# Normalised mixing layer with attention, gated delta and convolution branches, plus feed-forward

A Trainium2 kernel in Tile, and a series of changes to it. Each change is traced through the code, then its result is given.

The kernel normalises 1,024 tokens, projects them into convolution, gated delta and attention branches, joins the branches in an output projection, and then runs a feed-forward layer of 22 blocks, a down projection and a final norm. In the projections and the feed-forward layer each fp32 matmul operand is split into a rounded `F32R` part and a remainder; three matmuls form the product, and the up projection combines seven block products, `p1` to `p7`. Generators for the branches are interleaved by `weave`; the PE keeps program order through `manual_schedule`, while other ready work may be reordered. Buffers are slots of shared tags (`e8` eight, `s2` nine, `cv` four, `wh`, `wl`, `wr` and `at` two each), and PSUM holds two two-bank `mm` tiles and four one-bank `ms` tiles. Semaphores come from the recorded reads and writes of each tile, and DRAM scratch carries results between phases.

## The inputs

The reference program's inputs, by name, type and shape:

~~~text
x: float32 [1, 1024, 1024]
w_norm_mix: float32 [1, 1024]
w_mix_in: float32 [1, 1024, 3592]
w_sconv: float32 [1, 3, 256]
w_gdn_conv: float32 [1, 4, 1536]
gdn_a_log: float32 [1, 4]
gdn_dt_bias: float32 [1, 4]
w_gdn_norm: float32 [1, 128]
w_mix_out: float32 [1, 1024, 1024]
w_norm_ffn: float32 [1, 1024]
w_ffn_up: float32 [1, 1024, 5632]
w_ffn_conv: float32 [1, 3, 5632]
w_ffn_down: float32 [1, 2816, 1024]
w_norm_final: float32 [1024]
~~~

## The kernel

This version passes the check below. Parts that the changes do not touch are left out, as marked.

~~~python
from contextlib import ExitStack
import concourse.bass as bass
import concourse.tile as tile
from concourse import mybir
from concourse._compat import with_exitstack
from concourse.masks import make_identity
F32 = mybir.dt.float32
F32R = mybir.dt.float32r
AF = mybir.ActivationFunctionType
ALU = mybir.AluOpType
PSUM = bass.MemoryType.PSUM
DRAM = bass.MemoryType.DRAM
P = 128
L = 1024
D = 1024
KT = D // P
NB = L // P
GH = 4
SH = 4
FF = 2816
NF = FF // P
EPS = 1e-6
NEG = -1e30
_OFF = dict(scb=0, scc=256, sch=512, gq=768, gk=1280, gv=1792, gz=2304, gab=2816, sq=2824, sk=3080, sv=3336)
CM = [("sq", 0), ("sk", 0), ("gk", 0), ("gk", 1), ("gk", 2), ("gk", 3), ("gq", 0), ("sq", 1), ("sk", 1),
      ("gq", 1), ("gq", 2), ("gq", 3), ("gv", 0), ("gz", 0), ("gv", 1), ("gv", 2),
      ("gz", 1), ("gv", 3), ("gz", 2), ("gz", 3),
      ("scc", 0), ("sch", 0), ("scc", 1), ("sch", 1), ("scb", 0), ("scb", 1)]
C_WN = 0
C_WG = C_WN + KT
C_SC = C_WG + 1
C_GC = C_SC + 2 * 3
C_FC = C_GC + 12 * 4
C_AL = C_FC + 44 * 3
C_DT = C_AL + 4
C_N = C_DT + 4
X_AT = (1, 3, 4, 5)
R_SB0 = (1.323, 7)
R_GATE = (0.111, 8)
R_SB1 = (1.008, 70)
R_DEC = (0.471, 71)
R_P1 = (0.291, 80)
R_INV = (0.532, 110)
R_REST = (1.728, 155)
R_MO = 1.98
LB = 3
LAG = 3
AHEAD = 8
HP = 10
@with_exitstack
def trunk(ctx: ExitStack, tc: tile.TileContext, xT, x, cst, wcm, wsv, wout, wnf, wup, wdn, wfin, out):
    nc = tc.nc
    sb = ctx.enter_context(tc.tile_pool(name="sb", bufs=1))
    dr = ctx.enter_context(tc.tile_pool(name="dr", bufs=1, space=DRAM))
    BUFS = dict(x8=8, e8=8, at=2, cv=4, s2=9, wr=2, wh=2, wl=2)
    def T(shape, dt, tag, name, bufs=None):
        return sb.tile(shape, dt, tag=tag, name=name, bufs=bufs or BUFS.get(tag, 1))
    def x8(shape, name, dt=F32):
        return T(shape, dt, "x8", name)
    def e8(shape, name, dt=F32):
        return T(shape, dt, "e8", name)
    def cv(name, dt=F32, tag="cv"):
        return T([P, 1024], dt, tag, name)
    def s2(name, dt=F32, shape=(P, 520)):
        return T(list(shape), dt, "s2", name)
    def small(shape, name, bufs=1):
        return T(shape, F32, name, name, bufs=bufs)
    def f32(ap):
        return ap.bitcast(F32)
    def copy(out_, in_, scale=None):
        if scale is None:
            nc.scalar.activation(out_, in_, AF.Copy)
        else:
            nc.scalar.activation(out_, in_, AF.Copy, scale=scale)
    def tt(eng, out_, a, b, op):
        eng.tensor_tensor(out_, a, b, op=op)
    def stt(out_, a, s, b, op0, op1):
        nc.vector.scalar_tensor_tensor(out_, a, s, b, op0=op0, op1=op1)
    mul, add, sub = ALU.mult, ALU.add, ALU.subtract
    ck = small([P, C_N], "ck")
    nc.scalar.dma_start(ck, cst)
# ... lines 82 to 93 left out
    kscr = dr.tile([GH, P, L], F32, name="kscr")
    qscr = dr.tile([GH, P, L], F32, name="qscr")
    vscr = dr.tile([GH, P, L], F32, name="vscr")
    zscr = dr.tile([GH, P, L], F32, name="zscr")
    gscr = dr.tile([NB * GH, P], F32, name="gscr")
    yscr = dr.tile([KT, P, L], F32, name="yscr")
    x2scr = dr.tile([NB, P, D], F32, name="x2scr")
    gmid = dr.tile([NF, P, L], F32, name="gmid")
    pp = ctx.enter_context(tc.tile_pool(name="psa", bufs=1, space=PSUM))
    ctx.enter_context(tc.manual_schedule(engines={mybir.EngineType.PE}))
    def mm(name):
        return pp.tile([P, 1024], F32, tag="mm", name=name, bufs=2)
    def ms(name):
        return pp.tile([P, 512], F32, tag="ms", name=name, bufs=4)
    def split_w(raw, shape, name, tags):
        h = T(shape, F32R, tags[0], name + "h")
        l = T(shape, F32R, tags[1], name + "l")
        copy(h, raw)
        tt(nc.gpsimd, l, raw, f32(h), sub)
        return h, l
    def load_w(src, shape, name, tags=("wh", "wl")):
        raw = T(shape, F32, "wr", name)
        nc.sync.dma_start(raw, src)
        return split_w(raw, shape, name, tags)
# ... lines 118 to 121 left out
    def load_xT(k, parts=1):
        raw = cv(f"xT{k}")
        wn = ck[:, C_WN + k:C_WN + k + 1]
        w = L // parts
        for i in range(parts):
            t = slice(i * w, (i + 1) * w)
            nc.sync.dma_start(raw[:, t], xT[k * P:(k + 1) * P, t])
            h, l = xh[k // 2][:, k % 2, t], xl[k // 2][:, k % 2, t]
            copy(h, raw[:, t], scale=wn)
            stt(l, raw[:, t], wn, f32(h), mul, sub)
    def mm_cm(ps, w_h, w_l, k, first, last):
        for th in range(2):
            nc.tensor.matmul(ps[th], lhsT=w_h, rhs=xh[k // 2][:, k % 2, th * 512:(th + 1) * 512], start=first, stop=False)
        for th in range(2):
            nc.tensor.matmul(ps[th], lhsT=w_h, rhs=xl[k // 2][:, k % 2, th * 512:(th + 1) * 512], start=False, stop=False)
        for th in range(2):
            nc.tensor.matmul(ps[th], lhsT=w_l, rhs=xh[k // 2][:, k % 2, th * 512:(th + 1) * 512], start=False, stop=last)
    ssq = small([P, NB], "ssq")
    def load_x(i):
        xt = e8([P, 2, D], f"xs{i}")
        nc.sync.dma_start(xt, x[2 * i * P:(2 * i + 2) * P, :].rearrange("(a p) d -> p a d", p=P))
        return xt
    def square(i, xt):
        for a in range(2):
            nc.scalar.activation(xt[:, a, :], xt[:, a, :], AF.Square, accum_out=ssq[:, 2 * i + a:2 * i + a + 1])
    rstd = small([P, NB], "rstd")
    rb = T([P, L], F32, "rb", "rb")
    def stats():
        nc.scalar.activation(rstd, ssq, AF.Sqrt, bias=eps, scale=1.0 / D)
        nc.vector.reciprocal(rstd, rstd)
        diag = cv("diag")
        for i in range(NB):
            nc.vector.tensor_scalar(diag[:, i * P:(i + 1) * P], ident, rstd[:, i:i + 1], None, op0=mul)
        for th in range(2):
            pr = ms(f"prb{th}")
            nc.tensor.matmul(pr, lhsT=ones, rhs=diag[:, th * 512:(th + 1) * 512], start=True, stop=True)
            copy(rb[:, th * 512:(th + 1) * 512], pr)
    g1 = [mm("pm0"), mm("pm1")]
    g1b = [ms("pm2a"), ms("pm2b")]
    g1ps = [[g1[0][:, 0:512], g1[0][:, 512:1024]], [g1[1][:, 0:512], g1[1][:, 512:1024]], [g1b[0], g1b[1]]]
    xs = None
    for ks in ((0,), (1,), (2, 3), (4, 5), (6, 7)):
        n = len(ks) * P
        w_h, w_l = load_w(wcm[0:3, :, ks[0] * P:ks[0] * P + n].rearrange("t p k -> p t k"), [P, 3, n], f"wf{ks[0]}", ("at", "at") if ks[-1] == KT - 1 else ("wh", "wl"))
        for kk, k in enumerate(ks):
            load_xT(k, 2 if k == 0 else 1)
            if k == KT - 2:
                square(*xs)
            for t in range(3):
                if k == KT - 1 and t == 1:
                    stats()
                mm_cm(g1ps[t], w_h[:, t, kk * P:(kk + 1) * P], w_l[:, t, kk * P:(kk + 1) * P], k, k == 0, k == KT - 1)
            if k in X_AT:
                if xs is not None:
                    square(*xs)
                xs = (X_AT.index(k), load_x(X_AT.index(k)))
    def scaled(ps, name):
        p = cv(name)
        if len(ps) == 1:
            tt(nc.vector, p, ps[0], rb, mul)
        else:
            for th in range(2):
                s = slice(th * 512, (th + 1) * 512)
                tt(nc.vector, p[:, s], ps[th], rb[:, s], mul)
        return p
    def conv(p, name, w, taps):
        acc = cv(name)
        copy(acc, p, scale=w[:, taps - 1:taps])
        for s in range(1, taps):
            stt(acc[:, s:], p[:, :L - s], w[:, taps - 1 - s:taps - s], acc[:, s:], mul, add)
        return acc
    def silu_to(p, sg, dst):
        nc.scalar.activation(sg, p, AF.Sigmoid)
        tt(nc.gpsimd, p, p, sg, mul)
        nc.sync.dma_start(dst, p)
    qa, kk_, ql = {}, {}, e8([P, 2, L], "ql", F32R)
    scp = {}
    def halves(r):
        return slice(64 * r, 64 * r + 64), slice(64 - 64 * r, 128 - 64 * r)
    def epilogue(kind, j, ps):
        n = f"{kind}{j}"
        if kind == "scb":
            a = scp["conv", j]
            tt(nc.vector, a, ps[0], a, mul)
            nc.sync.dma_start(yscr[j], a)
            return
        finish(kind, j, scaled(ps, "p_" + n))
    def finish(kind, j, p):
        n = f"{kind}{j}"
        if kind in ("gq", "gk", "gv"):
            part = ("gq", "gk", "gv").index(kind)
            c0 = C_GC + (part * 4 + j) * 4
            acc = conv(p, "a_" + n, ck[:, c0:c0 + 4], 4)
            silu_to(acc, p, (qscr, kscr, vscr)[part][j])
        elif kind == "gz":
            sg = cv("s_" + n)
            silu_to(p, sg, zscr[j])
        elif kind == "sq":
            q = qa[j] = e8([P, 2, L], "qa" + n, F32R)
            for r in range(2):
                own, oth = halves(r)
                copy(q[own, r, :], p[own])
                copy(q[oth, r, :], p[own])
                tt(nc.gpsimd, ql[own, j, :], p[own], f32(q[own, r, :]), sub)
        elif kind == "sk":
            a = kk_[j] = e8([P, 2, L], "kk" + n, F32R)
            for r in range(2):
                own, oth = halves(r)
                copy(a[own, r, :], p[own])
                tt(nc.vector, a[oth, r, :], p[own], f32(a[own, r, :]), sub)
        elif kind in ("scc", "sch"):
            scp[kind] = p
            if kind == "sch":
                tt(nc.gpsimd, p, p, scp["scc"], mul)
                c0 = C_SC + j * 3
                a = scp["conv", j] = conv(p, "a_" + n, ck[:, c0:c0 + 3], 3)
                tt(nc.gpsimd, a, a, rb, mul)
    wts = {}
    done = set()
    def get_w(idx):
        if idx not in wts:
            kind, j = CM[idx]
            wts[idx] = load_w(wcm[idx], [P, 1024], f"w{kind}{j}")
        return wts[idx]
    def dense(first, last):
        for idx in range(first, last):
            kind, j = CM[idx]
            w_h, w_l = get_w(idx)
            pt = mm(f"pd{idx}")
            for k in range(KT):
                if k == 1 and idx + 1 < len(CM):
                    get_w(idx + 1)
                mm_cm([pt[:, 0:512], pt[:, 512:1024]], w_h[:, k * P:(k + 1) * P], w_l[:, k * P:(k + 1) * P], k, k == 0, k == KT - 1)
                if k == KT - 1:
                    epilogue(kind, j, [pt])
                    done.add(idx)
                yield
    vst = [e8([P, 4, 512], f"vst{i}", F32R) for i in range(2)]
    gab = small([P, NB, 8], "gab")
    def sv_gab():
        ws = [load_w(wsv[:, 4 * c:4 * c + 4, :], [P, 4, 264], f"wsv{c}") for c in range(2)]
        for i in range(0, NB, 2):
            if i % 4 == 0:
                pvs = [mm(f"psv{i}"), mm(f"psv{i + 1}")]
            half = slice((i % 4 // 2) * 512, (i % 4 // 2) * 512 + 512)
            for a, c in ((0, 0), (1, 0), (0, 1), (1, 1)) if i == NB - 2 else ((0, 0), (0, 1), (1, 0), (1, 1)):
                sv_mm(pvs[a][:, half], ws[c], 4 * c, i + a)
                if c == 1:
                    sv_out(pvs[a][:, half], i + a)
# ... lines 271 to 273 left out
    def sv_mm(pv, w, k0, i):
        t = slice(i * P, (i + 1) * P)
        for k in range(k0, k0 + 4):
            w_h, w_l = w[0][:, k % 4, :], w[1][:, k % 4, :]
            h, l = xh[k // 2][:, k % 2, t], xl[k // 2][:, k % 2, t]
            nc.tensor.matmul(pv[:, 0:264], lhsT=h, rhs=w_h, start=k == 0, stop=False)
            nc.tensor.matmul(pv[:, 0:264], lhsT=h, rhs=w_l, start=False, stop=False)
            nc.tensor.matmul(pv[:, 0:264], lhsT=l, rhs=w_h, start=False, stop=k == KT - 1)
    def sv_out(pv, i):
        r = rstd[:, i:i + 1]
        dst = vst[i // 4][:, i % 4, :].rearrange("p (h two d) -> p h two d", h=SH, two=2)
        src = pv[:, 0:256].rearrange("p (h d) -> p h d", h=SH)
        copy(dst[:, :, 0, :], src, scale=r)
        stt(dst[:, :, 1, :], src, r, f32(dst[:, :, 0, :]), mul, sub)
        copy(gab[:, i, :], pv[:, 256:264], scale=r)
    PIECES = []
    for h in range(SH):
        for tb in range(NB):
            hi = (tb + 1) * P
            while hi > 0:
                lo = max(0, hi - 512)
                PIECES.append((h, tb, lo, hi))
                hi = lo
    sbs = {}
    def sb_a(i):
        h, tb, lo, hi = PIECES[i]
        j, r = h // 2, h % 2
        own, _ = halves(r)
        n, w = (tb + 1) * P, hi - lo
        nm = f"{h}_{tb}_{lo}"
        pz = ms("pz" + nm)
        t = slice(tb * P, (tb + 1) * P)
        nc.tensor.matmul(pz[:, 0:w], lhsT=qa[j][:, r, t], rhs=kk_[j][:, r, lo:hi], start=True, stop=False)
        nc.tensor.matmul(pz[:, 0:w], lhsT=ql[own, j, t], rhs=kk_[j][own, r, lo:hi], start=False, stop=True)
        sg, om = s2("sg" + nm), s2("om" + nm)
        nc.scalar.activation(om[:, 0:w], pz[:, 0:w], AF.Sigmoid, scale=-0.125)
        nc.scalar.activation(sg[:, 0:w], pz[:, 0:w], AF.Sigmoid, scale=0.125)
        if hi == n:
            d = slice(w - P, w)
            nc.gpsimd.affine_select(om[:, d], om[:, d], pattern=[[-1, P]], compare_op=ALU.is_gt, fill=1.0, base=0, channel_multiplier=1)
            nc.gpsimd.affine_select(sg[:, d], sg[:, d], pattern=[[-1, P]], compare_op=ALU.is_gt, fill=0.0, base=0, channel_multiplier=1)
            nc.gpsimd.memset(om[:, w:w + 1], 1.0)
            init = 1.0
        else:
            init = sbs[i - 1][1][:, 0:1]
            nc.gpsimd.tensor_copy(om[:, w:w + 1], init)
        nc.vector.tensor_tensor_scan(om[:, 0:w][:, ::-1], om[:, 0:w][:, ::-1], om[:, 0:w][:, ::-1], init, op0=mul, op1=ALU.bypass)
        tt(nc.gpsimd, sg[:, 0:w], sg[:, 0:w], om[:, 1:w + 1], mul)
        sbs[i] = (sg, om)
    def sb_b(i):
        h, tb, lo, hi = PIECES[i]
        nm, w = f"{h}_{tb}_{lo}", hi - lo
        sg = sbs[i][0]
        pa = ms("pa" + nm)
        nb = w // P
        for b in range(nb):
            nc.tensor.transpose(out=pa[:, b * P:(b + 1) * P], in_=sg[:, b * P:(b + 1) * P], identity=ident)
        at = T([P, 4, 2, P], F32R, "at", "at" + nm)
        pav = pa[:, 0:w].rearrange("p (b t) -> p b t", b=nb)
        copy(at[:, 0:nb, 0, :], pav)
        tt(nc.vector, at[:, 0:nb, 1, :], pav, f32(at[:, 0:nb, 0, :]), sub)
        sbs[i] = (at, sbs[i][1])
    def sb_c(i):
        h, tb, lo, hi = PIECES[i]
        j, r = h // 2, h % 2
        own, _ = halves(r)
        n, nb = (tb + 1) * P, (hi - lo) // P
        at = sbs[i][0]
        if hi == n and tb % 2 == 0:
            sbs["po"] = ms(f"po{h}_{tb}")
        po = sbs["po"]
        for b in range(nb):
            s = lo // P + b
            nc.tensor.matmul(po[:, (tb % 2) * 256:(tb % 2) * 256 + 256], lhsT=vst[s // 4][:, s % 4, h * P:(h + 1) * P],
                             rhs=at[:, b, :, :].rearrange("p a t -> p (a t)"),
                             start=hi == n and b == 0, stop=lo == 0 and b == nb - 1)
        if lo == 0 and tb % 2 == 1:
            pv = po.rearrange("p (a two t) -> p a two t", a=2, two=2)
            yb = s2(f"yb{h}_{tb}")[own, 0:256]
            d = yb.rearrange("p (a t) -> p a t", a=2)
            copy(d, pv[0:64, :, 0, :])
            tt(nc.vector, d, pv[0:64, :, 1, :], d, add)
            tt(nc.vector, d, pv[64:128, :, 0, :], d, add)
            tt(nc.vector, d, pv[64:128, :, 1, :], d, add)
            nc.sync.dma_start(yscr[6 + j, own, (tb - 1) * P:(tb + 1) * P], yb)
    def sb_attention(j):
        per = len(PIECES) // 2
        first, last = j * per, (j + 1) * per
        for i in range(first, last + LB + 1):
            if i < last:
                sb_a(i)
            yield
            if first <= i - LB < last:
                sb_b(i - LB)
            yield
            if first <= i - LB - 1 < last:
                sb_c(i - LB - 1)
            yield
# ... lines 372 to 414 left out
    def load_blk(dst, scr, n):
        nc.sync.dma_start(dst, scr[:, :, n * P:(n + 1) * P].rearrange("h p c -> p h c"))
    def v4(t):
        return t[:, 0:512].rearrange("p (h c) -> p h c", h=GH)
    def load_gf(dst, n, m):
        nc.sync.dma_start(dst, gscr[n * GH:(n + m) * GH, :].rearrange("(o h) c -> o (h c)", o=1).broadcast_to([P, m * GH * P]))
    def decay(g, n):
        for h in range(GH):
            stt(g[:, h, :], g[:, h, :], Gc[:, n, h:h + 1], maskadd, sub, ALU.min)
    def bc(ap, m=P):
        return ap.unsqueeze(2).broadcast_to([P, GH, m])
    def decays():
        for n in range(0, NB, 4):
            ut = e8([P, 4, GH, P], f"U{n}")
            U.append(ut)
            load_gf(ut.rearrange("p m h c -> p (m h c)"), n, 4)
            yield
            for m in range(4):
                decay(ut[:, m], n + m)
                yield
            nc.scalar.activation(ut, ut, AF.Exp)
            yield
    def prep1():
        kbs = {}
        def load_k(n):
            kbs[n] = v4(s2(f"kb{n}"))
            load_blk(kbs[n], kscr, n)
# ... lines 442 to 468 left out
    def inverse():
# ... lines 470 to 472 left out
        X = Xf.rearrange("p (i j) -> p i j", i=32)
# ... lines 474 to 490 left out
    QB = [(slice(64 * p, 64 * p + 32), slice(64 * p + 32, 64 * p + 64)) for p in range(2)]
# ... lines 492 to 582 left out
    S = {}
# ... lines 584 to 630 left out
    def post(n):
        s = st[n]
        pt = ms(f"pyt{n}")
        for h in range(GH):
            nc.tensor.transpose(out=pt[:, h * P:(h + 1) * P], in_=s["on"][:, h, :], identity=ident)
        y = v4(s2(f"yg{n}"))
        stt(y, v4(pt), ck[:, C_WG:C_WG + 1], s["zb"], mul, mul)
        done.add(("post", n))
        nc.sync.dma_start(yscr[2:6, :, n * P:(n + 1) * P].rearrange("h p c -> p h c"), y)
    def adv(gen, steps=1):
        for _ in range(steps):
            with tc.high_priority(offset=HP):
                if next(gen, "end") == "end":
                    return False
        return True
    def weave(main, *others):
        credit = [0.0] * len(others)
        for step, _ in enumerate(main):
            for i, (g, rate, first) in enumerate(others):
                credit[i] += rate if step >= first else 0
                while credit[i] >= 1:
                    credit[i] -= 1
                    adv(g)
    def chained(*gens):
        for g in gens:
            yield from g
    def after(ready, gen):
        while not ready():
            yield
        yield from gen
    def mark(what):
        done.add(what)
        yield
    def set_log_exp():
        tc.keep_in_program_order(nc.scalar.preload_act_table_set("natural_log_exp_and_others"))
# ... lines 666 to 695 left out
    def load_wo(k):
        t = x8([P, 2, D], f"wo{k}", F32R)
        h, l = t[:, 0, :], t[:, 1, :]
        raw = T([P, D], F32, "wr", f"wor{k}")
        nc.sync.dma_start(raw, wout[k * P:(k + 1) * P, :])
        copy(h, raw)
        tt(nc.gpsimd if k % 2 else nc.vector, l, raw, f32(h), sub)
        wo[k] = (h, l)
# ... lines 704 to 719 left out
    def finish_early():
        for (kind, j), p in early:
            finish(kind, j, p)
            yield
# ... lines 724 to 737 left out
    def mo_load(n):
# ... lines 739 to 743 left out
        yh = [s2(f"yh{n}{a}", F32R)[:, 0:512].rearrange("p (k t) -> p k t", k=4) for a in range(2)]
        for lo, hi in ((2, 8), (0, 2)) if n == 0 else ((0, 8),):
            nc.sync.dma_start(yr[:, lo:hi, :], yscr[lo:hi, :, n * P:(n + 1) * P].rearrange("k p t -> p k t"))
            for a in range(2):
                b, e = max(lo, 4 * a), min(hi, 4 * a + 4)
                if b < e:
                    h = yh[a][:, b - 4 * a:e - 4 * a, :]
                    copy(h, yr[:, b:e, :])
                    tt(nc.vector, yl[:, b:e, :], yr[:, b:e, :], f32(h), sub)
        nc.sync.dma_start(xr, x[n * P:(n + 1) * P, :])
        mo[n] = (xr, yh, yl, mm(f"pmo{n}"))
    def mo_mm(n, ks):
        xr, yh, yl, po = mo[n]
        for k in ks:
            h, l = yh[k // 4][:, k % 4, :], yl[:, k, :]
            wh_, wl_ = wo[k]
            first, last = k == (2 if n == 0 else 0), k == (1 if n == 0 else KT - 1)
            for c in range(2):
                nc.tensor.matmul(po[:, c * 512:(c + 1) * 512], lhsT=h, rhs=wh_[:, c * 512:(c + 1) * 512], start=first, stop=False)
            for c in range(2):
                nc.tensor.matmul(po[:, c * 512:(c + 1) * 512], lhsT=h, rhs=wl_[:, c * 512:(c + 1) * 512], start=False, stop=False)
            for c in range(2):
                nc.tensor.matmul(po[:, c * 512:(c + 1) * 512], lhsT=l, rhs=wh_[:, c * 512:(c + 1) * 512], start=False, stop=last)
            yield
    HALF = D // 2
    FAC = {}
    H2_TAG = ("wr", "wr", "wh", "wh", "wl", "wl", "at", "at")
    def mo_ep(n):
        xr, _, _, po = mo[n]
        tt(nc.vector, xr, xr, po, add)
        h2 = cv(f"h2{n}", tag=H2_TAG[n])
        q2 = small([P, 1], "q2", bufs=2)
        nc.scalar.activation(h2, xr, AF.Square, accum_out=q2)
        nc.scalar.activation(q2, q2, AF.Sqrt, bias=eps, scale=1.0 / D)
        nc.vector.reciprocal(q2, q2)
        stt(h2, xr, q2, wnb, mul, mul)
        nc.sync.dma_start(x2scr[n], xr)
        mo[n] = h2
    def factor(what, n, src, tile_of):
        if what not in FAC:
            FAC[what] = [tile_of([P, 4, HALF], f"f{what}{a}", F32R) for a in "hl"]
        ph = ms(f"ph{what}{n}")
        for k in range(4):
            nc.tensor.transpose(out=ph[:, k * P:(k + 1) * P], in_=src[:, k * P:(k + 1) * P], identity=ident)
        t = slice(n * P, (n + 1) * P)
        dh, dl = (f[:, :, t] for f in FAC[what])
        phv = ph.rearrange("p (k t) -> p k t", k=4)
        copy(dh, phv)
        tt(nc.vector, dl, phv, f32(dh), sub)
    LO, HI = slice(0, HALF), slice(HALF, D)
    def mo_tr(n):
        h2 = mo[n]
        if n < NB // 2:
            factor("B11", n, h2[:, LO], e8)
            factor("B21", n, h2[:, HI], e8)
            return
        m = n - NB // 2
        h1 = mo[m]
        tt(nc.gpsimd, h1[:, LO], h2[:, LO], h1[:, LO], sub)
        factor("T1", m, h1[:, LO], e8)
        factor("B22", m, h2[:, HI], e8)
        tt(nc.gpsimd, h2[:, LO], h2[:, HI], h2[:, LO], sub)
        tt(nc.gpsimd, h2[:, HI], h2[:, HI], h1[:, LO], sub)
        tt(nc.gpsimd, h1[:, HI], h1[:, HI], h2[:, HI], sub)
    def mo_late(what, last=None):
        for m in range(NB // 2 - 1) if last is None else (last,):
            h1, h2 = mo[m], mo[m + NB // 2]
            factor(what, m, {"T2": h2[:, HI], "T3": h2[:, LO], "T4": h1[:, HI]}[what], x8)
    raws, ops, acc_of = {}, {}, {}
    OP_TAGS = ("s2",) * 4 + ("wh", "wl", "wr") * 2
    n_ops = [0]
    def op_tile(name):
        tag = OP_TAGS[n_ops[0] % len(OP_TAGS)]
        n_ops[0] += 1
        if tag == "s2":
            return [s2(name + a, F32R)[:, 0:HALF] for a in "hl"]
        t = T([P, 2, HALF], F32R, tag, name)
        return [t[:, 0, :], t[:, 1, :]]
    up_tiles = {}
    def up_load(i):
        if i < NF and i not in raws:
            if i == 0:
                raws[i] = [cv(f"wu{i}{a}") for a in range(2)]
            else:
                if not up_tiles:
                    up_tiles["raw"] = x8([P, 2, D], "wu")
                    up_tiles["sum"] = x8([P, 4, HALF], "ws")
                raws[i] = [up_tiles["raw"][:, a, :] for a in range(2)]
            for a in range(2):
                nc.sync.dma_start(raws[i][a], wup[2 * i + a])
    sums = {}
    def up_sum(i, what):
        if i == 0:
            if not sums:
                t = T([P, 2, HALF], F32, "rb", "ws0")
                sums.update({(0, "S1"): t[:, 0, :], (0, "S2"): t[:, 1, :], (0, "S4"): t[:, 0, :], (0, "S3"): t[:, 1, :]})
            return sums[0, what]
        return up_tiles["sum"][:, ("S1", "S2", "S4", "S3").index(what), :]
    def up_op(i, what):
        up_load(i)
        g, v = raws[i]
        a11, a12, a21, a22 = g[:, LO], g[:, HI], v[:, LO], v[:, HI]
        h, l = op_tile(f"{what}_{i}")
        src = {"A11": a11, "A12": a12, "A22": a22}.get(what)
        if src is None:
            src = up_sum(i, what)
            if what == "S1":
                tt(nc.gpsimd, src, a21, a22, add)
            elif what == "S2":
                tt(nc.vector, src, up_sum(i, "S1"), a11, sub)
            elif what == "S4":
                tt(nc.vector, src, a12, up_sum(i, "S2"), sub)
            else:
                tt(nc.gpsimd, src, a11, a21, sub)
        copy(h, src)
        tt(nc.vector if what != "A22" else nc.gpsimd, l, src, f32(h), sub)
        ops[i, what] = h, l
    def product(o, i, what, fac, first):
        h, l = ops.pop((i, what))
        bh, bl = FAC[fac]
        for k in range(4):
            wk = slice(k * P, (k + 1) * P)
            for j, (w, b) in enumerate(((h, bh), (h, bl), (l, bh))):
                nc.tensor.matmul(o, lhsT=w[:, wk], rhs=b[:, k, :], start=first and k + j == 0, stop=k == 3 and j == 2,
                                 skip_group_check=not first)
    class Pair:
        def __init__(self, i):
            self.i = i
            self.x = mm(f"pu{i}")[:, 0:HALF]
            self.u, self.v = (cv(f"u{a}{i}", tag="at" if i % 2 else "cv") for a in "gv")
        def p1(self):
            product(self.x, self.i, "A11", "B11", True)
            copy(self.u[:, LO], self.x)
        def p2(self):
            y = ms(f"py{self.i}")
            product(y, self.i, "A12", "B21", True)
            tt(nc.vector, self.u[:, LO], y, self.u[:, LO], add)
        def p5(self):
            self.z = ms(f"pz{self.i}")
            product(self.z, self.i, "S1", "T1", True)
            copy(self.v[:, HI], self.z)
        def p6(self):
            product(self.x, self.i, "S2", "T2", False)
            copy(self.u[:, HI], self.x)
        def p3(self):
            product(self.z, self.i, "S4", "B22", False)
            tt(nc.vector, self.u[:, HI], self.z, self.u[:, HI], add)
        def p7(self):
            product(self.x, self.i, "S3", "T3", False)
            tt(nc.vector, self.v[:, HI], self.x, self.v[:, HI], add)
        def p4(self):
            product(self.x, self.i, "A22", "T4", False)
            copy(self.v[:, LO], self.x)
        def conv(self, half):
            src = (self.u, self.v)[half]
            t = 2 * self.i + half
            acc = cv(f"ua{t}")
            w = ck[:, C_FC + t * 3:C_FC + t * 3 + 3]
            copy(acc, src, scale=w[:, 2:3])
            stt(acc[:, 1:], src[:, :L - 1], w[:, 1:2], acc[:, 1:], mul, add)
            stt(acc[:, 2:], src[:, :L - 2], w[:, 0:1], acc[:, 2:], mul, add)
            if half == 0:
                nc.scalar.activation(acc, acc, AF.Silu)
                self.g = acc
            else:
                tt(nc.vector, acc, self.g, acc, mul)
                nc.sync.dma_start(gmid[self.i], acc)
    def out_proj():
        mo_load(0)
        for n in range(NB):
            if n + 1 < NB:
                mo_load(n + 1)
            yield from mo_mm(n, (2, 3, 4, 5, 6, 7, 0, 1) if n == 0 else range(KT))
            mo_ep(n)
            if n > 0:
                mo_tr(n - 1)
    weave(out_proj(), (rest, R_MO, 0))
    SEQ = [(i, w) for i in range(NF) for w in (("A11", "A12", "S1", "S2", "S4", "S3") if i == 0 else ("A11", "S1", "S2", "A12", "S4", "S3")) + ("A22",)]
    used, made = [0], [0]
    def ahead(n=1, far=AHEAD):
        used[0] += n
        while made[0] < min(len(SEQ), used[0] + far):
            up_op(*SEQ[made[0]])
            made[0] += 1
    ahead(0, 4)
    prev = Pair(0)
    prev.p1()
    mo_late("T2")
    prev.p2()
    mo_tr(NB - 1)
    mo_late("T2", NB // 2 - 1)
    mo_late("T3")
    mo_late("T3", NB // 2 - 1)
    mo_late("T4")
    mo_late("T4", NB // 2 - 1)
    ahead(2)
    prev.p5()
    ahead()
    prev.p6()
    ahead()
    prev.p3()
    ahead()
    prev.p7()
    ahead()
    for i in range(1, NF):
        pr = Pair(i)
        pr.p1()
        ahead()
        pr.p5()
        ahead()
        prev.p4()
        ahead()
        prev.conv(0)
        pr.p6()
        ahead()
        prev.conv(1)
        pr.p2()
        ahead()
        pr.p3()
        ahead()
        pr.p7()
        ahead()
        prev = pr
    prev.p4()
    prev.conv(0)
    prev.conv(1)
    wfb = T([P, D], F32, "rb", "wfb")
    nc.sync.dma_start(wfb, wfin.broadcast_to([P, D]))
    q3 = small([P, 2, NB], "q3")
    NG = NF // 2
    def down_load(c, g):
        cs = slice(c * 512, (c + 1) * 512)
        w = load_w(wdn[2 * g * P:(2 * g + 2) * P, cs].rearrange("(f p) e -> p f e", p=P), [P, 2, 512], f"wd{c}_{g}")
        gr = x8([P, 2, L], f"gr{c}_{g}")
        nc.sync.dma_start(gr, gmid[2 * g:2 * g + 2].rearrange("f p t -> p f t"))
        gh, gl = e8([P, 2, L], f"gh{c}_{g}", F32R), e8([P, 2, L], f"gl{c}_{g}", F32R)
        for f in range(2):
            copy(gh[:, f, :], gr[:, f, :])
            tt(nc.vector, gl[:, f, :], gr[:, f, :], f32(gh[:, f, :]), sub)
        return w + (gh, gl)
    def down_mm(o, g, t, ops):
        w_h, w_l, gh, gl = ops
        tk = slice(t * P, (t + 1) * P)
        for f in range(2):
            nc.tensor.matmul(o, lhsT=gh[:, f, tk], rhs=w_h[:, f, :], start=g == 0 and f == 0, stop=False)
            nc.tensor.matmul(o, lhsT=gh[:, f, tk], rhs=w_l[:, f, :], start=False, stop=False)
            nc.tensor.matmul(o, lhsT=gl[:, f, tk], rhs=w_h[:, f, :], start=False, stop=g == NG - 1 and f == 1)
    def x2_load(c):
        for i in range(2):
            x3.append(e8([P, 4, 512], f"x3_{2 * c + i}"))
            nc.sync.dma_start(x3[2 * c + i], x2scr[4 * i:4 * i + 4, :, c * 512:(c + 1) * 512].rearrange("t p d -> p t d"))
    def down_out(c, t, o):
        d = x3[2 * c + t // 4][:, t % 4, :]
        tt(nc.vector, d, o, d, add)
        jk = cv(f"y{c}_{t}")[:, 0:512]
        nc.scalar.activation(jk, d, AF.Square, accum_out=q3[:, c, t:t + 1])
        if c == 0:
            tt(nc.gpsimd, d, d, wfb[:, 0:512], mul)
        else:
            r = small([P, 1], "r3", bufs=4)
            tt(nc.vector, r, q3[:, 0, t:t + 1], q3[:, 1, t:t + 1], add)
            nc.scalar.activation(r, r, AF.Sqrt, bias=eps, scale=1.0 / D)
            nc.vector.reciprocal(r, r)
            e = x3[t // 4][:, t % 4, :]
            copy(e, e, scale=r)
            stt(d, d, r, wfb[:, 512:], mul, mul)
            nc.sync.dma_start(out[t * P:(t + 1) * P, 0:512], e)
            nc.sync.dma_start(out[t * P:(t + 1) * P, 512:], d)
    x3 = []
    def down(c):
        acc = [ms(f"pdm{c}_{t}") for t in range(4)]
        def group(g, t, ops):
            if t == 4 and len(acc) == 4:
                big = [mm(f"pdn{c}_{i}") for i in range(2)]
                acc.extend(big[i % 2][:, (i // 2) * 512:(i // 2 + 1) * 512] for i in range(4))
            down_mm(acc[t], g, t, ops)
        mm_first = (4, 5, 6, 7, 0, 1, 2, 3)
        for g in range(NG - 2):
            ops = down_ops.pop((c, g), None) or down_load(c, g)
            for t in mm_first if c else range(NB):
                group(g, t, ops)
        ops = [down_load(c, g) for g in (NG - 2, NG - 1)]
        for t in range(NB + LAG):
            if t < NB:
                group(NG - 2, mm_first[t], ops[0])
            if t >= LAG:
                u = mm_first[t - LAG]
                group(NG - 1, u, ops[1])
                down_out(c, u, acc[u])
    down_ops = {}
# ... lines 1034 to 1037 left out
def kernel(x, w_norm_mix, w_mix_in, w_sconv, w_gdn_conv, gdn_a_log, gdn_dt_bias, w_gdn_norm,
# ... lines 1039 to 1046 left out
    def pack(w, cols):
        return con(np.stack([w[:, c:c + P].reshape(KT, P, P).transpose(1, 0, 2).reshape(P, KT * P) for c in cols]))
# ... lines 1049 to 1066 left out
    aps = {n: nc.dram_tensor(n + "_in", a.shape, F32, kind="ExternalInput").ap() for n, a in arrays.items()}
    out = nc.dram_tensor("out_dram", (L, D), F32, kind="ExternalOutput").ap()
# ... lines 1069 to 1073 left out
~~~

## The check

Each version is built for the chip and then run in the instruction-level simulator with its race detector on. The run must end, and the outputs must be finite and agree with the reference within bounds. A version can fail by a data race (a PSUM bank conflict among them), a semaphore race, a deadlock, NaN or inf, wrong values, a read of memory that it has not written, or a refusal by the build. The simulator fills memory that was never written with NaN and refuses most reads of bytes that still belong to an earlier tile. Tile gives a tile its slot at its first write; tiles of one tag take their slots in the order in which the code first writes them, while other ready work may be reordered; a deadlock over slots is found when the kernel is built.

## Change 1, to the kernel above

This one passes the check and is taken as given; a later change starts from it.

~~~diff
--- before.py
+++ after.py
@@ -194,7 +194,7 @@
         nc.scalar.activation(sg, p, AF.Sigmoid)
         tt(nc.gpsimd, p, p, sg, mul)
         nc.sync.dma_start(dst, p)
-    qa, kk_, ql = {}, {}, e8([P, 2, L], "ql", F32R)
+    qa, ql, kk_ = {}, {}, {}
     scp = {}
     def halves(r):
         return slice(64 * r, 64 * r + 64), slice(64 - 64 * r, 128 - 64 * r)
@@ -218,11 +218,13 @@
             silu_to(p, sg, zscr[j])
         elif kind == "sq":
             q = qa[j] = e8([P, 2, L], "qa" + n, F32R)
+            lo = ql[j] = e8([P, 2, L], "ql" + n, F32R)
             for r in range(2):
                 own, oth = halves(r)
                 copy(q[own, r, :], p[own])
                 copy(q[oth, r, :], p[own])
-                tt(nc.gpsimd, ql[own, j, :], p[own], f32(q[own, r, :]), sub)
+                tt(nc.gpsimd, lo[own, r, :], p[own], f32(q[own, r, :]), sub)
+                copy(lo[oth, r, :], f32(lo[own, r, :]))
         elif kind == "sk":
             a = kk_[j] = e8([P, 2, L], "kk" + n, F32R)
             for r in range(2):
@@ -298,13 +300,12 @@
     def sb_a(i):
         h, tb, lo, hi = PIECES[i]
         j, r = h // 2, h % 2
-        own, _ = halves(r)
         n, w = (tb + 1) * P, hi - lo
         nm = f"{h}_{tb}_{lo}"
         pz = ms("pz" + nm)
         t = slice(tb * P, (tb + 1) * P)
         nc.tensor.matmul(pz[:, 0:w], lhsT=qa[j][:, r, t], rhs=kk_[j][:, r, lo:hi], start=True, stop=False)
-        nc.tensor.matmul(pz[:, 0:w], lhsT=ql[own, j, t], rhs=kk_[j][own, r, lo:hi], start=False, stop=True)
+        nc.tensor.matmul(pz[:, 0:w], lhsT=ql[j][:, r, t], rhs=kk_[j][:, r, lo:hi], start=False, stop=True)
         sg, om = s2("sg" + nm), s2("om" + nm)
         nc.scalar.activation(om[:, 0:w], pz[:, 0:w], AF.Sigmoid, scale=-0.125)
         nc.scalar.activation(sg[:, 0:w], pz[:, 0:w], AF.Sigmoid, scale=0.125)
~~~

## Change 2, to the kernel above

~~~diff
--- before.py
+++ after.py
@@ -869,7 +869,8 @@
     class Pair:
         def __init__(self, i):
             self.i = i
-            self.x = mm(f"pu{i}")[:, 0:HALF]
+            self.bank = mm(f"pu{i}")
+            self.x, self.z = self.bank[:, 0:HALF], self.bank[:, HALF:]
             self.u, self.v = (cv(f"u{a}{i}", tag="at" if i % 2 else "cv") for a in "gv")
         def p1(self):
             product(self.x, self.i, "A11", "B11", True)
@@ -879,7 +880,6 @@
             product(y, self.i, "A12", "B21", True)
             tt(nc.vector, self.u[:, LO], y, self.u[:, LO], add)
         def p5(self):
-            self.z = ms(f"pz{self.i}")
             product(self.z, self.i, "S1", "T1", True)
             copy(self.v[:, HI], self.z)
         def p6(self):
@@ -918,7 +918,7 @@
             if n > 0:
                 mo_tr(n - 1)
     weave(out_proj(), (rest, R_MO, 0))
-    SEQ = [(i, w) for i in range(NF) for w in (("A11", "A12", "S1", "S2", "S4", "S3") if i == 0 else ("A11", "S1", "S2", "A12", "S4", "S3")) + ("A22",)]
+    SEQ = [(i, w) for i in range(NF) for w in (("A11", "A12", "S1", "S2", "S4", "S3") if i == 0 else ("A11", "S1", "S2", "S4", "S3", "A12")) + ("A22",)]
     used, made = [0], [0]
     def ahead(n=1, far=AHEAD):
         used[0] += n
@@ -949,19 +949,19 @@
         pr = Pair(i)
         pr.p1()
         ahead()
-        pr.p5()
-        ahead()
         prev.p4()
         ahead()
         prev.conv(0)
-        pr.p6()
+        pr.p5()
         ahead()
         prev.conv(1)
-        pr.p2()
+        pr.p6()
         ahead()
         pr.p3()
         ahead()
         pr.p7()
+        ahead()
+        pr.p2()
         ahead()
         prev = pr
     prev.p4()
~~~

The change puts `self.z` into the second half of the `mm` tile that holds `self.x`, and moves `p5`, `p6` and `p2` later, with `A12` moved in `SEQ`. Two things are to be checked: whether the `start=True` matmul of `p5` leaves the sum in `self.x` intact, and whether each tile from `op_tile` gets a slot that earlier products release before it is needed.

`mm` gives a `[P, 1024]` fp32 tile, 4,096 bytes per partition, which is two banks of 2 KiB. `self.x` is columns 0 to 511 and `self.z` columns 512 to 1023, so each fills one bank. The Trainium skill's page "PSUM — Partial Sum Buffer" says that a starting matmul clears the bits of its own bank only. The `start=True` of `p5` therefore leaves the bits and data of `self.x` alone, and `p6`, `p7` and `p4` still add. `p2` still precedes the next pass's `prev.conv(0)`, which reads `self.u`.

`OP_TAGS` has ten places: four `s2` places of two slots each, 8 of 9, and `wh`, `wl` and `wr` twice each, with two slots each. Operand n thus needs what operand n - 10 held. The products pop in the order of `SEQ`, except that `A11` of pair i is popped one place before `A22` of pair i - 1. Operand n - 10 is popped by use n - 9, and operand n not before use n - 1. The PE keeps program order, so every slot is released before it is needed.

Verdict: it passes the check.

Result: the version passed the check.

## Change 3, on top of change 2

~~~diff
--- before.py
+++ after.py
@@ -918,7 +918,10 @@
             if n > 0:
                 mo_tr(n - 1)
     weave(out_proj(), (rest, R_MO, 0))
-    SEQ = [(i, w) for i in range(NF) for w in (("A11", "A12", "S1", "S2", "S4", "S3") if i == 0 else ("A11", "S1", "S2", "S4", "S3", "A12")) + ("A22",)]
+    SEQ = [(0, w) for w in ("A11", "A12", "S1", "S2", "S4", "S3")]
+    for i in range(1, NF):
+        SEQ += [(i, "A11"), (i - 1, "A22")] + [(i, w) for w in ("S1", "S2", "S4", "S3", "A12")]
+    SEQ.append((NF - 1, "A22"))
     used, made = [0], [0]
     def ahead(n=1, far=AHEAD):
         used[0] += n
~~~

The change rebuilds `SEQ` so that `A11` of each pair is prepared before `A22` of the preceding pair, matching the order in which the products use them. Two things are to be checked: whether `product` finds every operand in `ops` when it pops it, and whether `raws[i - 1]` still holds the weights of pair `i - 1` when `up_op` builds its `A22`.

The products pop `A11` of pair i, `A22` of pair i - 1, then `S1`, `S2`, `S4`, `S3` and `A12`, which is now the order of `SEQ`. Inside the loop each `ahead()` raises `used` by one and fills `ops` eight places beyond it. Every key is present when `product` pops it.

`up_op(i, "A11")` calls `up_load(i)`, which issues the weight DMAs of pair i. For every i of 1 or more, `raws[i]` is a view of the one tile `up_tiles["raw"]`. From i = 2 on, those DMAs overwrite the weights of pair i - 1, and `up_op(i - 1, "A22")` comes after them in the code. There `i not in raws` is false, so nothing is reloaded, and the recorded dependence makes the read wait for the new weights. Pair 0 escapes because its weights lie in separate `cv` tiles.

So for pairs 1 to 20, `A22` is built from the next pair's `v[:, HI]`. `p4` adds that product into `self.x` and copies it to `self.v[:, LO]`, which spoils tokens 0 to 511 of these blocks in `gmid`, and two more through the convolution.

Verdict: it gives wrong values.

Result: the version gave wrong values.

~~~text
output 0 (1, 1024, 1024): relative error 8.313e-01 (under 2e-2 is asked for); farthest at (0, 305, 167): -11.683998107910156 for 4.190650463104248
~~~

## Change 4, on top of change 1

~~~diff
--- before.py
+++ after.py
@@ -34,6 +34,7 @@
 C_AL = C_FC + 44 * 3
 C_DT = C_AL + 4
 C_N = C_DT + 4
+QL_AT = {("gk", 0): 0, ("sk", 1): 1}
 X_AT = (1, 3, 4, 5)
 R_SB0 = (1.323, 7)
 R_GATE = (0.111, 8)
@@ -224,7 +225,6 @@
                 copy(q[own, r, :], p[own])
                 copy(q[oth, r, :], p[own])
                 tt(nc.gpsimd, lo[own, r, :], p[own], f32(q[own, r, :]), sub)
-                copy(lo[oth, r, :], f32(lo[own, r, :]))
         elif kind == "sk":
             a = kk_[j] = e8([P, 2, L], "kk" + n, F32R)
             for r in range(2):
~~~

The change removes the copy that writes the `oth` partitions of each `ql[j]` tile, and adds a table `QL_AT`. Two things are to be checked: whether every partition of `ql[j]` that the second matmul of `sb_a` reads has been written, and whether the `own` partitions from the `nc.gpsimd` subtraction are complete before that matmul.

`halves(0)` gives `own` as partitions 0 to 63 and `oth` as 64 to 127; `halves(1)` gives the reverse. After the change the only write into a `ql[j]` tile is the subtraction into `lo[own, r, :]`. Row 0 is written in partitions 0 to 63 and row 1 in partitions 64 to 127, which is half of the tile. `QL_AT` is defined, but the change adds no line that reads it.

The second matmul of `sb_a` still takes `lhsT=ql[j][:, r, t]`, all 128 partitions. The first piece is `(0, 0, 0, 128)`, so j = 0, r = 0 and t covers columns 0 to 127. It reads partitions 64 to 127 of row 0 of `ql[0]`, which no line has written.

The `own` half is in order: the write on `nc.gpsimd` and the matmul's read touch the same tile, so the matmul waits for the subtraction. No such wait can cover the other half, since there is no write to wait for. A chip would multiply whatever lies there by the low part of k and add it to the scores.

Verdict: it reads memory that it has not written, or goes out of bounds.

Result: the version read memory that it had not written, or went out of bounds.

~~~text
RuntimeError: Attempt to read data for sbuf tensor qlsq0_419 (id: 70) accessed memory that's partially uninitialized
~~~

## Change 5, on top of change 2

~~~diff
--- before.py
+++ after.py
@@ -810,7 +810,7 @@
             h1, h2 = mo[m], mo[m + NB // 2]
             factor(what, m, {"T2": h2[:, HI], "T3": h2[:, LO], "T4": h1[:, HI]}[what], x8)
     raws, ops, acc_of = {}, {}, {}
-    OP_TAGS = ("s2",) * 4 + ("wh", "wl", "wr") * 2
+    OP_TAGS = ("wh", "wl", "wr", "s2", "wh", "wl", "wr", "s2", "s2", "s2")
     n_ops = [0]
     def op_tile(name):
         tag = OP_TAGS[n_ops[0] % len(OP_TAGS)]
~~~

The change reorders `OP_TAGS`, so that the first operands from `op_tile` take `wh`, `wl` and `wr` slots instead of `s2` slots. Two things are to be checked: whether the nine `s2` slots cover the operand pairs alive at once, and whether the first operands can get their slots before `prev.p1` while `h2` tiles placed by `H2_TAG` await the transposes of `mo_late`.

In the new `OP_TAGS` the `s2` places are 3, 7, 8 and 9. Four pairs of tiles take 8 of the nine `s2` slots within any ten operands, so that tag covers its share.

`ahead(0, 4)` stands before `prev.p1()` and builds `A11`, `A12`, `S1` and `S2` of pair 0. They now take `wh`, `wl`, `wr` and `s2`. `H2_TAG` has placed `h2` of blocks 0 and 1 in `wr`, of 2 and 3 in `wh`, and of 4 and 5 in `wl`. Each of these tags has two slots, so all three are full.

The tiles in `wh` are `mo[2]` and `mo[3]`, and their right halves are still to be transposed by `mo_late("T4")` and `mo_late("T4", NB // 2 - 1)`. Those transposes follow `prev.p1()` in the code, and `manual_schedule` keeps the PE in program order. So `p1` waits for `A11`, the first write of `A11` waits for a `wh` slot, that slot waits for the transposes, and the transposes wait behind `p1`. The circle is closed; `A12` is blocked in the same way behind `wl`.

Verdict: it deadlocks.

Result: the version deadlocked.

~~~text
DeadlockException: Deadlock detected!
Tile x3_0_8614 (needed by I-8615, InstDMACopy from kernel.py::994) is waiting for a slot of tag 'e8' of pool 'sb' (bufs=8); all of that tag's slots are held by fB11h_4986, fB11l_4987, fB21h_4995, fB21l_4996, fB22h_5340, fB22l_5341, fT1h_5331, fT1l_5332.
Tile A11_0_5515 (needed by I-5516, InstActivation from kernel.py::72) is waiting for a slot of tag 'wh' of pool 'sb' (bufs=2); all of that tag's slots are held by h22_5080, h23_5161.
Tile A12_0_5518 (needed by I-5519, InstActivation from kernel.py::72) is waiting for a slot of tag 'wl' of pool 'sb' (bufs=2); all of that tag's slots are held by h24_5242, h25_5323.
Tile wfb_8611 (needed by I-8612, InstDMACopy from kernel.py::971) is waiting for a slot of tag 'rb' of pool 'sb' (bufs=1); all of that tag's slots are held by ws0_5522.
[cut]
~~~

## Change 6, on top of change 2

~~~diff
--- before.py
+++ after.py
@@ -918,7 +918,7 @@
             if n > 0:
                 mo_tr(n - 1)
     weave(out_proj(), (rest, R_MO, 0))
-    SEQ = [(i, w) for i in range(NF) for w in (("A11", "A12", "S1", "S2", "S4", "S3") if i == 0 else ("A11", "S1", "S2", "S4", "S3", "A12")) + ("A22",)]
+    SEQ = [(i, w) for i in range(NF) for w in (("A11", "A12", "S1", "S2", "S4", "S3") if i == 0 else ("A11", "S1", "S2", "A12", "S4", "S3")) + ("A22",)]
     used, made = [0], [0]
     def ahead(n=1, far=AHEAD):
         used[0] += n
~~~

The change prepares `A12` before `S4` and `S3` in `SEQ` for pairs after the first, while the products still use `A12` after both. Two things are to be checked: whether every operand is in `ops` when its `product` pops it, and whether the slots held longer by `A12` are released before a later `op_tile` of the same tag must have them.

For a pair i after the first, `SEQ` holds `A11` at 7i, `S1` at 7i + 1, `S2` at 7i + 2, `A12` at 7i + 3, `S4` at 7i + 4 and `S3` at 7i + 5. Counting uses from zero, the products pop `A11` at 7i - 1, `S1`, `S2`, `S4` and `S3` at 7i + 1 to 7i + 4, `A12` at 7i + 5, and `A22` at 7i + 7, or 7i + 6 for the last pair. No operand is popped more than one use before its place in `SEQ`, while `ahead` keeps eight places filled beyond `used`. Every key is in `ops`.

`OP_TAGS` repeats after ten operands. Its four `s2` places need 8 of nine slots, and `wh`, `wl` and `wr` occur twice each with two slots each. Operand n therefore needs only that operand n - 10 has been released.

`A12` has the longest delay, two uses: it is built as number 7i + 3 and popped at 7i + 5. Operand 7i + 13, ten later, is popped no earlier than use 7i + 12. The PE runs in program order, so the product of `A12` comes first and releases its slots in time.

Verdict: it passes the check.

Result: the version passed the check.

## Change 7, on top of change 2

~~~diff
--- before.py
+++ after.py
@@ -850,11 +850,14 @@
             if what == "S1":
                 tt(nc.gpsimd, src, a21, a22, add)
             elif what == "S2":
-                tt(nc.vector, src, up_sum(i, "S1"), a11, sub)
-            elif what == "S4":
-                tt(nc.vector, src, a12, up_sum(i, "S2"), sub)
+                tt(nc.vector, src, a21, a22, add)
+                tt(nc.vector, src, src, a11, sub)
+            elif what == "S3":
+                tt(nc.gpsimd, src, a11, a21, sub)
             else:
-                tt(nc.gpsimd, src, a11, a21, sub)
+                tt(nc.vector, src, a11, a12, add)
+                tt(nc.vector, src, src, a21, sub)
+                tt(nc.vector, src, src, a22, sub)
         copy(h, src)
         tt(nc.vector if what != "A22" else nc.gpsimd, l, src, f32(h), sub)
         ops[i, what] = h, l
~~~

The change computes `S2` and `S4` directly from the weight blocks in `raws[i]`, in place in their `up_sum` buffers, instead of from `S1` and `S2`. Two things are to be checked: whether the new chain for `S4` equals `a12` minus `S2`, and whether each half of `ws0` that two sums share is overwritten only after its earlier sum has been read.

In the version it starts from, `S1` is `a21 + a22`, `S2` is `S1 - a11` and `S4` is `a12 - S2`. Written out, `S4` is a12 - (a21 + a22 - a11), which equals a11 + a12 - a21 - a22. The new `else` branch adds `a11` and `a12`, then subtracts `a21` and `a22`, so it forms the same sum; only `S4` reaches it, since `S3` has its own branch. `S2` becomes a21 + a22 - a11, also unchanged. Each step works in place on identical elements, and each `nc.vector` step waits for the one whose result it reads.

For pair 0, `S1` and `S4` share `t[:, 0, :]` of `ws0`, and `S2` and `S3` share `t[:, 1, :]`. `SEQ` builds `S1`, `S2`, `S4`, `S3`. Each `up_op` issues its `copy(h, src)` and its subtraction into `l` before it returns, so both readers of `S1` precede the first write of `S4`, and both readers of `S2` precede `S3`. The recorded dependences make each overwrite wait. No sum reads another sum's half any longer. Later pairs have four separate quarters in `ws`.

Verdict: it passes the check.

Result: the version passed the check.

## Change 8, on top of change 7

~~~diff
--- before.py
+++ after.py
@@ -819,34 +819,26 @@
             return [s2(name + a, F32R)[:, 0:HALF] for a in "hl"]
         t = T([P, 2, HALF], F32R, tag, name)
         return [t[:, 0, :], t[:, 1, :]]
-    up_tiles = {}
     def up_load(i):
         if i < NF and i not in raws:
             if i == 0:
                 raws[i] = [cv(f"wu{i}{a}") for a in range(2)]
+                for a in range(2):
+                    nc.sync.dma_start(raws[i][a], wup[2 * i + a])
             else:
-                if not up_tiles:
-                    up_tiles["raw"] = x8([P, 2, D], "wu")
-                    up_tiles["sum"] = x8([P, 4, HALF], "ws")
-                raws[i] = [up_tiles["raw"][:, a, :] for a in range(2)]
-            for a in range(2):
-                nc.sync.dma_start(raws[i][a], wup[2 * i + a])
-    sums = {}
-    def up_sum(i, what):
-        if i == 0:
-            if not sums:
-                t = T([P, 2, HALF], F32, "rb", "ws0")
-                sums.update({(0, "S1"): t[:, 0, :], (0, "S2"): t[:, 1, :], (0, "S4"): t[:, 0, :], (0, "S3"): t[:, 1, :]})
-            return sums[0, what]
-        return up_tiles["sum"][:, ("S1", "S2", "S4", "S3").index(what), :]
+                t = x8([P, 2, D], f"wu{i}")
+                nc.sync.dma_start(t, wup[2 * i:2 * i + 2].rearrange("t p k -> p t k"))
+                raws[i] = [t[:, a, :] for a in range(2)]
     def up_op(i, what):
+        if i >= NF or (i, what) in ops:
+            return
         up_load(i)
         g, v = raws[i]
         a11, a12, a21, a22 = g[:, LO], g[:, HI], v[:, LO], v[:, HI]
         h, l = op_tile(f"{what}_{i}")
         src = {"A11": a11, "A12": a12, "A22": a22}.get(what)
         if src is None:
-            src = up_sum(i, what)
+            src = f32(l)
             if what == "S1":
                 tt(nc.gpsimd, src, a21, a22, add)
             elif what == "S2":
@@ -866,15 +858,20 @@
         bh, bl = FAC[fac]
         for k in range(4):
             wk = slice(k * P, (k + 1) * P)
-            for j, (w, b) in enumerate(((h, bh), (h, bl), (l, bh))):
-                nc.tensor.matmul(o, lhsT=w[:, wk], rhs=b[:, k, :], start=first and k + j == 0, stop=k == 3 and j == 2,
-                                 skip_group_check=not first)
+            nc.tensor.matmul(o, lhsT=h[:, wk], rhs=bh[:, k, :], start=first and k == 0, stop=False)
+            nc.tensor.matmul(o, lhsT=h[:, wk], rhs=bl[:, k, :], start=False, stop=False)
+            nc.tensor.matmul(o, lhsT=l[:, wk], rhs=bh[:, k, :], start=False, stop=k == 3)
+    CVS = ("cv", "cv", "at", "at", "cv", "cv")
+    n_cv = [0]
+    def cvx(name):
+        n_cv[0] += 1
+        return cv(name, tag=CVS[(n_cv[0] - 1) % len(CVS)])
     class Pair:
         def __init__(self, i):
             self.i = i
             self.bank = mm(f"pu{i}")
             self.x, self.z = self.bank[:, 0:HALF], self.bank[:, HALF:]
-            self.u, self.v = (cv(f"u{a}{i}", tag="at" if i % 2 else "cv") for a in "gv")
+            self.u, self.v = cvx(f"uu{i}"), cvx(f"uv{i}")
         def p1(self):
             product(self.x, self.i, "A11", "B11", True)
             copy(self.u[:, LO], self.x)
~~~

The change loads each later pair's weights into its own `x8` tile, forms sums in `l`, drops `skip_group_check` from `product`, and takes `self.u` and `self.v` from a six-entry tag rotation. Two things are to be checked: whether matmuls resuming a stopped sum with `start=False` are accepted, and whether the four `cv` slots suffice for consecutive pairs and the `acc` tiles of `conv`.

`p6`, `p7` and `p4` resume `self.x`, and `p3` resumes `self.z`, with `start=False`. The Trainium skill's page "PSUM — Partial Sum Buffer" says that the last-matmul flag has no observable effect and that the bits stay set until the next starting matmul on that bank. `self.x` and `self.z` lie in separate banks, so on the chip the resumed sums add; whether the build accepts them without `skip_group_check` the printed lines do not show.

`CVS` spends two of its six entries per pair: pair 0 takes `cv`, pair 1 `at`, pair 2 `cv`, and pair 3 `cv` again. In pass i = 3 the first writes under `cv` are `uu3` in `p1`, `ua4` in `prev.conv(0)`, `uv3` in `p5` and `ua5` in `prev.conv(1)`. `conv(0)` releases `uu2`; then `uv2`, `uu3`, `ua4` and `uv3` hold all four slots.

`ua5` needs a fifth. `ua4` and `uv2` are last read by `conv(1)`, which must write `ua5`. `uu3` and `uv3` wait for pair 3's `conv`, whose `ua6` comes after `ua5`. Nothing can be released.

Each sum in `f32(l)` is read by `copy(h, src)` before the last subtraction writes the remainder over it.

Verdict: it deadlocks.

Result: the version deadlocked.

~~~text
DeadlockException: Deadlock detected!
Tile x3_0_8680 (needed by I-8681, InstDMACopy from kernel.py::994) is waiting for a slot of tag 'e8' of pool 'sb' (bufs=8); all of that tag's slots are held by fB11h_4986, fB11l_4987, fB21h_4995, fB21l_4996, fB22h_5340, fB22l_5341, fT1h_5331, fT1l_5332.
Tile ua5_6109 (needed by I-6110, InstActivation from kernel.py::74) is waiting for a slot of tag 'cv' of pool 'sb' (bufs=4); all of that tag's slots are held by ua4_6085, uu3_6048, uv2_5910, uv3_6049.
Tile S3_6_6426 (needed by I-6427, InstTensorTensor from kernel.py::76) is waiting for a slot of tag 'wr' of pool 'sb' (bufs=2); all of that tag's slots are held by S1_5_6221, S3_5_6286.
[cut]
~~~
